# A change to a kernel

A Trainium2 kernel in Tile. Each change is traced through the code before it is run; then its result is given, and at the end why.

## The inputs

From the reference program:

~~~python
D_MODEL = 1024
BATCH = 1
SEQ = 512
DEPTH = 2
GRID_W = 64
CTX_LEN = 256
N_MIXERS = 3
EPS = 1e-6
POOL_WINDOWS = (2, 4, 8, 16)
POOL_GROUPS = 4
POOL_GW = D_MODEL // POOL_GROUPS
HEAD_DIM = 128
N_HEADS = D_MODEL // HEAD_DIM
N_KV_HEADS = N_HEADS // 2
QKV_WIDTH = (N_HEADS + 2 * N_KV_HEADS) * HEAD_DIM
ROPE_BASE = 10000.0
Q_BLOCK = 128
CHUNK = 128
GMLP_HALF = 2 * D_MODEL
GMLP_GROUPS = 8
GMLP_GW = GMLP_HALF // GMLP_GROUPS
D_FF = 4 * D_MODEL
kernel_name = "hybrid_pool_gqa_gmlp_dit_block"
_drawn_inputs = setup_inputs
def setup_inputs(seed: int = 0) -> dict:
    key = jax.random.key(seed)
    ks = jax.random.split(key, 24)
    f32 = jnp.float32
    D = D_MODEL
    nP, nA, nG = n_layers_of(0), n_layers_of(1), n_layers_of(2)
    def nrm(k, shape, s):
        return jax.random.normal(k, shape, f32) * s
    return {
        "x": nrm(ks[0], (BATCH, SEQ, D), 1.0),
        "c": nrm(ks[1], (BATCH, D), 1.0),
        "ctx": nrm(ks[2], (BATCH, CTX_LEN, D), 1.0),
        "c_ctx": nrm(ks[3], (D,), 1.0),
        "ada_w": nrm(ks[4], (DEPTH, D, 6 * D), 0.5 * D ** -0.5),
        "ada_b": nrm(ks[5], (DEPTH, 6 * D), 0.02),
        "norm_g": 1.0 + nrm(ks[6], (DEPTH, 2, D), 0.02),
        "mlp_w1": nrm(ks[7], (DEPTH, D, D_FF), D ** -0.5),
        "mlp_w2": nrm(ks[8], (DEPTH, D_FF, D), D_FF ** -0.5),
        "pool_w": nrm(ks[9], (nP, POOL_GROUPS, POOL_GW, POOL_GW), POOL_GW ** -0.5),
        "pool_scale": 1.0 + nrm(ks[10], (nP, D), 0.02),
        "attn_w_qkv": nrm(ks[11], (nA, D, QKV_WIDTH), D ** -0.5),
        "attn_w_o": nrm(ks[12], (nA, N_HEADS * HEAD_DIM, D), (N_HEADS * HEAD_DIM) ** -0.5),
        "attn_q_g": 1.0 + nrm(ks[13], (nA, HEAD_DIM), 0.02),
        "attn_k_g": 1.0 + nrm(ks[14], (nA, HEAD_DIM), 0.02),
        "gm_w_in": nrm(ks[15], (nG, D, 2 * GMLP_HALF), D ** -0.5),
        "gm_ln_g": 1.0 + nrm(ks[16], (nG, GMLP_HALF), 0.02),
        "gm_ln_b": nrm(ks[17], (nG, GMLP_HALF), 0.02),
        "gm_ws": nrm(ks[18], (nG, GMLP_GROUPS, CHUNK, CHUNK), CHUNK ** -0.5),
        "gm_bs": nrm(ks[19], (nG, GMLP_GROUPS, CHUNK), 0.02),
        "gm_w_out": nrm(ks[20], (nG, GMLP_HALF, D), GMLP_HALF ** -0.5),
        "final_g": 1.0 + nrm(ks[21], (D,), 0.02),
    }
def setup_inputs(seed=0):
    import zlib
    import numpy as np
    out = dict(_drawn_inputs(seed))
    spreads = {}
    factors = {'ctx': 5.938,
     'norm_g': 4.136,
     'pool_scale': 8.0,
     'attn_q_g': 26.809,
     'attn_k_g': 28.134,
     'final_g': 7.471}
    for name, (base, spread) in spreads.items():
        noise = np.random.default_rng([zlib.crc32(name.encode()), seed]).standard_normal(out[name].shape)
        drawn = base * np.exp(spread * noise) if base else spread * noise
        out[name] = __import__('jax').numpy.asarray(drawn.astype(out[name].dtype))
    for name, factor in factors.items():
        out[name] = (out[name] * factor).astype(out[name].dtype)
    return out
~~~

## The kernel

This version passes the check below. Parts that the changes do not touch are left out, as marked.

~~~python
import math
from contextlib import ExitStack
import concourse.bass as bass
import concourse.tile as tile
from concourse import mybir
from concourse._compat import with_exitstack
F32 = mybir.dt.float32
F32R = mybir.dt.float32r
AF = mybir.ActivationFunctionType
ALU = mybir.AluOpType
AX = mybir.AxisListType
P = 128
D = 1024
KT = D // P
SEQ = 512
CTX = 256
T = SEQ + CTX
FF = 4096
CH = 256
NCH = FF // CH
HD = 128
NH = 8
NKV = 4
EPS = 1e-6
WINDOWS = (2, 4, 8, 16)
PAD = 8
PADW = PAD + SEQ + PAD + CTX + PAD
LAT0 = PAD
CTX0 = PAD + SEQ + PAD
GRID_W = 64
PASSES = ((0, 0), (0, 1), (1, 0))
CG = 4
ADA_1 = (0, 2, 4, 5, 6, 1, 7, 3, 8, 9, 10, 11)
STRASSEN_FROM = (5, 4)
BEHIND = 600
@with_exitstack
def dit_block_kernel(ctx: ExitStack, tc: tile.TileContext, xT, cols, adab, adaw, w1, w2, wqkv, wo,
                     poolw, gvec, rope, edge, eye, out):
    nc = tc.nc
    act, dve, pool, pe = nc.scalar, nc.vector, nc.gpsimd, nc.tensor
    def sb(stack, name, bufs):
        return stack.enter_context(tc.tile_pool(name=name, bufs=bufs))
# ... lines 43 to 51 left out
    mm, aux = (ctx.enter_context(tc.tile_pool(name=n, bufs=b, space=bass.MemoryType.PSUM))
# ... lines 53 to 58 left out
    def new(p, shape, dt, tag, bufs=None):
        uid[0] += 1
        kw = {"bufs": bufs} if bufs else {}
        return p.tile(shape, dt, tag=tag, name=f"{tag}{uid[0]}", **kw)
    def ps_mm():
        return new(mm, [P, 1024], F32, "mm")
    def ps_aux():
        return new(aux, [P, 512], F32, "aux")
    def hilo(hi, lo, src, lo_eng=dve):
        act.activation(hi, src, AF.Copy)
        lo_eng.tensor_tensor(lo, src, hi.bitcast(F32), op=ALU.subtract)
    ident = const.tile([P, P], F32, tag="ident", name="ident")
    nc.sync.dma_start(ident, eye)
    pcol = const.tile([P, 8, KT], F32, tag="pcol", name="pcol")
    nc.sync.dma_start(pcol, cols)
    h_lat = big.tile([P, KT, SEQ], F32, tag="h_lat", name="h_lat")
    h_ctx = big.tile([P, KT, CTX], F32, tag="h_ctx", name="h_ctx")
    praw = (praws, [P, 1024], F32, "praw")
    ada_acc = ada_r = None
    edges = pp.tile([P, 4, 2, PAD], F32, tag="edges", name="edges")
# ... lines 79 to 82 left out
    bcol = pp.tile([P, 2, 48], F32, tag="bcol", name="bcol")
# ... lines 84 to 88 left out
    pw = pp.tile([P, KT, 256], F32, tag="pw", name="pw")
# ... lines 90 to 95 left out
    ones_r = const.tile([P, P], F32R, tag="ones", name="ones")
# ... lines 97 to 100 left out
    neghalf = const.tile([P, 8], F32, tag="neghalf", name="neghalf")
    pool.memset(neghalf, -0.5)
    mod = [const.tile([P, 48, 2], F32, tag=f"mod{i}", name=f"mod{i}") for i in range(2)]
    dve.tensor_copy(mod[1], bcol[:, 1].unsqueeze(2).to_broadcast([P, 48, 2]))
    am = [[const.tile([P, KT, 2], F32, tag=f"am{i}{j}", name=f"am{i}{j}") for j in range(2)] for i in range(2)]
    gp = const.tile([P, KT, 2], F32, tag="gp", name="gp")
    s_f = const.tile([P, KT, 2], F32, tag="s_f", name="s_f")
# ... lines 108 to 115 left out
    dve.tensor_copy(s_w[:, :, :2], s_f)
    def load_w(src, lo_eng=dve, ring=None, raw=None):
        t = new(wp, [P, 2, 1024], F32R, "w")
        if raw is None:
            raw = new(*(ring or (raws, [P, 1024], F32, "raw")))
            nc.sync.dma_start(raw, src)
        hilo(t[:, 0], t[:, 1], raw, lo_eng)
        return t
    def a_scale(i, j, k0, k1):
        ns = 1 if i and j else 2
        g = pcol[:, 2 * i + j, k0:k1].unsqueeze(2).to_broadcast([P, k1 - k0, ns])
        s = (1 + 3 * j) * 8
        dve.scalar_tensor_tensor(am[i][j][:, k0:k1, :ns], mod[i][:, s + k0 : s + k1, :ns], 1.0, g, op0=ALU.add, op1=ALU.mult)
    def ada_done(i, b):
        k0 = 4 * (b % 2)
        if b // 2 in (1, 4):
            a_scale(i, b // 2 // 3, k0, k0 + 4)
        if i == 0 and b // 2 == 2:
            g = pcol[:, 4, k0 : k0 + 4].unsqueeze(2).to_broadcast([P, 4, 2])
            dve.tensor_tensor(gp[:, k0 : k0 + 4], mod[0][:, 16 + k0 : 20 + k0], g, op=ALU.mult)
    def ada0_block(b):
        ada0_done(b, ada0_products(b))
    def ada0_products(b):
        ps = ps_aux()
        for u in range(4):
            if (b, u) in ((5, 3), (9, 3)):
                t = new(mc, [P, 1024], F32, "mc")
                nc.sync.dma_start(t, adaw[0, b, u])
            elif b in landing:
                t = landing[b][:, u]
                nc.sync.dma_start(t, adaw[0, b, u])
            elif early:
                t = early.pop(0)
            else:
                t = new(*praw)
                nc.sync.dma_start(t, adaw[0, b, u])
            for kk in range(2):
                kt = 2 * u + kk
                o = kt % CG * (P // CG)
                pe.matmul(ps[o : o + P // CG, :512], s_w[:, kt], t[:, kk * 512 : kk * 512 + 512],
                          start=kt < CG, stop=kt >= KT - CG)
        row = new(sc, [P, 512], F32, "sc")
        act.activation(row, ps[:, :512], AF.Copy)
        return row
    def ada0_done(b, row):
        pt = ps_aux()
        for c in range(4):
            pe.transpose(pt[:, c * P : c * P + P], row[:, c * P : c * P + P], ident)
        tmp = new(sm, [P, 4, 2], F32, "sm8")
        sums = pt.rearrange("p (c j s) -> p c s j", c=4, j=CG)[:, :, :2]
        dve.tensor_reduce(tmp, sums, axis=AX.X, op=ALU.add)
        bias = bcol[:, 0, 4 * b : 4 * b + 4].unsqueeze(2).to_broadcast([P, 4, 2])
        dve.tensor_tensor(mod[0][:, 4 * b : 4 * b + 4], tmp, bias, op=ALU.add)
        ada_done(0, b)
    def ada1_block(b):
# ... lines 171 to 186 left out
        for s in streams:
            r = ada_r
            hilo(r[0], r[1], acc[:, s])
            ps = ps_aux()
            for x in range(2):
                pe.matmul(ps, ones_r, r[x], start=x == 0, stop=x == 1)
            row = new(sc, [1, 512], F32, "sc")
            act.activation(row, ps[:1], AF.Copy)
            rows.append(row)
        yield
        for s, row in zip(streams, rows):
            pt = ps_aux()
            for c in range(4):
                pe.transpose(pt[:, c : c + 1], row[:, c * P : c * P + P], ident[:1, :1])
            x = mod[1][:, 4 * b : 4 * b + 4, s]
            dve.tensor_tensor(x, pt[:, :4], x, op=ALU.add)
        ada_done(1, b)
    def hs(k0, k1, c0, n):
        if c0 < SEQ:
            return h_lat[:, k0:k1, c0 : c0 + n]
        return h_ctx[:, k0:k1, c0 - SEQ : c0 - SEQ + n]
    def new_m(name, ctx_too=True):
        parts = [[big.tile([P, KT, SEQ], F32R, tag=t, name=f"{name}_{t}") for t in ("m_hi", "m_lo")]]
        if ctx_too:
            parts.append([[mc.tile([P, 4, CTX], F32R, tag="mc", name=f"{name}_c{x}{i}") for i in range(2)] for x in range(2)])
        return parts
    def ms(m, x, k, c0, n):
        if c0 < SEQ:
            return m[0][x][:, k, c0 : c0 + n]
        k0, k = (k.start // 4, slice(k.start % 4, (k.stop - 1) % 4 + 1)) if isinstance(k, slice) else (k // 4, k % 4)
        return m[1][x][k0][:, k, c0 - SEQ : c0 - SEQ + n]
    def squares(acc, k, w, c0, n, place=None, eng=dve):
        if acc is None:
            acc = new(accp[0], [P, w, n], F32, accp[1]) if place is None else place
            act.activation(acc, hs(k, k + w, c0, n), AF.Square)
        else:
            sq = new(sc, [P, w, n], F32, "sc")
            act.activation(sq, hs(k, k + w, c0, n), AF.Square)
            eng.tensor_tensor(acc, acc, sq, op=ALU.add)
        return acc
    def all_squares(c0, n, place=None, k1=KT):
        acc, w = None, 512 // n if place is None else place.shape[1]
        for k in range(0, k1, w):
            acc = squares(acc, k, w, c0, n, place)
        return acc
    def rstd_cols(n, accs, ps):
        m = n // P
        sums = [acc[:, j] for acc in accs for j in range(acc.shape[1])]
        for i in range(m):
            for j, x in enumerate(sums):
                pe.matmul(ps[:, i : i + 1], x[:, i * P : i * P + P], ones[:, :1], start=j == 0, stop=j == len(sums) - 1)
        var = new(sm, [P, m], F32, "sm8")
        dve.tensor_scalar(var, ps[:, :m], 1.0 / D, EPS, op0=ALU.mult, op1=ALU.add)
        rr = new(sm, [P, m], F32, "sm8")
        pool.tensor_tensor(rr, var, neghalf[:, :m], op=ALU.pow)
        return rr
    def spread_rstd(n, accs, bank=None):
        ps, o = (ps_aux(), 256) if bank else (ps_mm(), 512)
        rr = rstd_cols(n, accs, ps)
        return spread(rr, n, ps[:, o : o + n])
    def spread(rr, n, ps):
        for i in range(n // P):
            pe.matmul(ps[:, i * P : i * P + P], rr[:, i : i + 1].to_broadcast([P, P]), ident, start=True, stop=True)
        return ps
    def rstd(c0, n, acc=None, place=None, bank=None):
        ps = spread_rstd(n, [all_squares(c0, n) if acc is None else acc], bank)
        rb = new(rbp[0], [P, n], F32, rbp[1]) if place is None else place
        act.activation(rb, ps, AF.Copy)
        return rb
    def modulated(i, j, ranges, m, both=True):
        for k in range(0, KT, 2):
            for c0, n, rb in ranges:
                s = 0 if c0 < SEQ else 1
                w = 512 // n
                for k0 in range(k, k + 2, w):
                    t = new(sc, [P, w, n], F32, "sc")
                    dve.tensor_tensor(t, hs(k0, k0 + w, c0, n), rb.unsqueeze(1).to_broadcast([P, w, n]), op=ALU.mult)
                    for x in range(w):
                        a, b = am[i][j][:, k0 + x, s : s + 1], mod[i][:, 24 * j + k0 + x, s : s + 1]
                        if not both or (k0 + x) % 2 == 0:
                            act.activation(t[:, x], t[:, x], AF.Identity, scale=a, bias=b)
                        else:
                            dve.tensor_scalar(t[:, x], t[:, x], a, b, op0=ALU.mult, op1=ALU.add)
                    hilo(ms(m, 0, slice(k0, k0 + w), c0, n), ms(m, 1, slice(k0, k0 + w), c0, n), t)
            yield
    def norm_steps(i, j, c0, n, m, acc=None, place=None, bank=None):
        rb = rstd(c0, n, acc, place, bank)
        yield
        yield from modulated(i, j, [(c0, n, rb)], m)
    def step(steps):
        while steps:
            try:
                next(steps[0])
                return
            except StopIteration:
                steps.pop(0)
    def run(*steps):
        steps = list(steps)
        while steps:
            step(steps)
    def add_gated(dt, ps, gate, c0, n):
        s = 0 if c0 < SEQ else 1
        h = hs(dt, dt + 1, c0, n)[:, 0]
        dve.scalar_tensor_tensor(h, ps, gate[:, dt, s : s + 1], h, op0=ALU.mult, op1=ALU.add)
    def blocks_of(ranges):
        for c0, n in ranges:
            while n > 0:
                k = min(n, 512 - c0 % 512)
                yield c0, k
                c0, n = c0 + k, n - k
    def m1_chunk(ws, outs, m, groups):
        n = max(c + n for rs in groups for c, n in rs)
        pss = []
        for _ in range(0, len(ws), 1024 // n):
            ps = ps_mm()
            pss.extend(ps[:, i * n : i * n + n] for i in range(1024 // n))
        for ranges in groups:
            for w, ps in zip(ws, pss):
                for k in range(KT):
                    for wx in range(2):
                        lhs = w[:, wx, k * P : k * P + P]
                        for ax in range(2 - wx):
                            for c0, cn in blocks_of(ranges):
                                pe.matmul(ps[:, c0 : c0 + cn], lhs, ms(m, ax, k, c0, cn),
                                          start=k + wx + ax == 0, stop=k == KT - 1 and wx == 1)
        m1_done(outs, pss)
    def m1_done(outs, pss):
        for a, ps in zip(outs, pss):
            n = ps.shape[1]
            r = new(rp, [P, T], F32, "r")[:, :n]
            act.activation(r, ps, AF.Relu)
            hi = a[:, 0, :n]
            act.activation(hi, r, AF.Square)
            act.activation(r, r, AF.Square)
            dve.tensor_tensor(a[:, 1, :n], r, hi.bitcast(F32), op=ALU.subtract)
    def strassen_inputs(m, xs, tmp, cuts):
        def quarter(i, j):
            return [m[0][x][:, 4 * i : 4 * i + 4, 256 * j : 256 * j + 256] for x in range(2)]
        def total(dst, a, b, op):
            s, e = (new(tmp[0], [P, 4, 256], F32, tmp[1]) for _ in range(2))
            with tc.high_priority(offset=-BEHIND):
                for o, x in ((s, 0), (e, 1)):
                    dve.tensor_tensor(o, a[x].bitcast(F32), b[x].bitcast(F32), op=op)
                dve.tensor_tensor(s, s, e, op=ALU.add)
                hilo(dst[0], dst[1], s)
        b11, b12, b21, b22 = (quarter(i, j) for i in range(2) for j in range(2))
        b7, b6, b1 = ([t[:, x] for x in range(2)] for t in xs)
        sums = ((b7, b21, b22, ALU.add), (b6, b11, b12, ALU.add), (b1, b11, b22, ALU.add),
                (b12, b12, b22, ALU.subtract), (b21, b21, b11, ALU.subtract))
        def steps(todo):
            for x in todo:
                total(*x)
                yield
        return (b22, b12, b21, b11, b7, b6, b1), [steps(sums[i:j]) for i, j in zip((0,) + cuts, cuts + (5,))]
    def m1_strassen(raw, inputs, a, op, m=None):
        op = op()
        a11, a12, a21, a22 = (raw[:, i, 512 * j : 512 * j + 512] for i in range(2) for j in range(2))
        ps, px, py = ps_mm(), ps_aux(), ps_aux()
        places = [ps[:, i * 256 : i * 256 + 256] for i in range(4)] + [px[:, :256], px[:, 256:], py[:, :256]]
        parts = [(a11, a12, ALU.add, -1), (a11, None, None, 1), (a22, None, None, 1), (a21, a22, ALU.add, -1),
                 (a12, a22, ALU.subtract, 1), (a21, a11, ALU.subtract, 1), (a11, a22, ALU.add, 1)]
        if m:
            parts += [(a12, None, None, 1), (a21, None, None, 1)]
        got = []
        for n, (x, y, how, sign) in enumerate(parts):
            w = op(n)
            got.append(w)
            if y is not None:
                t = new(sc, [P, 512], F32, "sc")
                pool.tensor_tensor(t, x, y, op=how)
                x = t
            if sign > 0:
                hilo(w[:, 0], w[:, 1], x, pool if n == 6 else dve)
            else:
                act.activation(w[:, 0], x, AF.Copy, scale=-1.0)
                dve.scalar_tensor_tensor(w[:, 1], x, -1.0, w[:, 0].bitcast(F32), op0=ALU.mult, op1=ALU.subtract)
            if n < 7:
                for k in range(4):
                    for wx in range(2):
                        for ax in range(2 - wx):
                            pe.matmul(places[n], w[:, wx, k * P : k * P + P], inputs[n][ax][:, k],
                                      start=k + wx + ax == 0, stop=k == 3 and wx == 1)
        q = ps.rearrange("p (q n) -> p q n", q=4)
        t = new(sc, [P, 2, 256], F32, "sc")
        act.activation(t, q[:, 0::3], AF.Copy)
        c, d = (new(rp, [P, T], F32, "r")[:, :512].rearrange("p (q n) -> p q n", q=2) for _ in range(2))
        dve.tensor_tensor(c, q[:, 1:3], t, op=ALU.subtract)
        for i in range(2):
            dve.tensor_tensor(d[:, i], q[:, 2 - i], t[:, i], op=ALU.add)
        dve.tensor_tensor(d, d, px.rearrange("p (q n) -> p q n", q=2), op=ALU.add)
        dve.tensor_tensor(d, d, py[:, :256].unsqueeze(1).to_broadcast([P, 2, 256]), op=ALU.add)
        blocks = a.rearrange("p t x (b n) -> p (t x b) n", n=256)
        todo = [(c, c, 1, 5), (d, d, 0, 7)]
        if m:
            pc = ps_aux()
            for t, ws in enumerate(((got[1], got[7]), (got[8], got[2]))):
                for k in range(KT):
                    for wx in range(2):
                        for ax in range(2 - wx):
                            pe.matmul(pc[:, t * 256 : t * 256 + 256], ws[k // 4][:, wx, k % 4 * P : k % 4 * P + P],
                                      ms(m, ax, k, SEQ, CTX), start=k + wx + ax == 0, stop=k == KT - 1 and wx == 1)
            todo.append((new(sc, [P, 2, 256], F32, "sc"), pc.rearrange("p (q n) -> p q n", q=2), 2, 6))
        for r, src, o, stride in todo:
            hi, lo = (blocks[:, o + x : o + x + stride + 1 : stride] for x in (0, 3))
            act.activation(r, src, AF.Relu)
            act.activation(hi, r, AF.Square)
            act.activation(r, r, AF.Square)
            dve.tensor_tensor(lo, r, hi.bitcast(F32), op=ALU.subtract)
    beside = []
    def m2_chunk(ws, a, gate, ranges, side=None, start=(), at=6, each=None):
        blocks = list(blocks_of(ranges))
        for dt in range(KT):
            if dt in (4, 7):
                step(beside)
            if side is not None:
                if dt == at:
                    side.extend(start)
                step(side)
            if dt % 4 < 2:
                ps = ps_mm()
                places = [ps[:, c0 % SEQ + i * SEQ : c0 % SEQ + i * SEQ + n] for i, (c0, n) in enumerate(blocks)]
            else:
                places = [ps_aux()[:, :n] for _, n in blocks]
            for t in range(2):
                for wx in range(2):
                    lhs = ws[t][:, wx, dt * P : dt * P + P]
                    for ax in range(2 - wx):
                        for ps, (c0, n) in zip(places, blocks):
                            pe.matmul(ps, lhs, a[:, t, ax, c0 : c0 + n], start=t + wx + ax == 0,
                                      stop=t == 1 and wx == 1)
            for ps, (c0, n) in zip(places, blocks):
                add_gated(dt, ps, gate, c0, n)
            if each:
                each(dt)
    def mlp(i, m, total, last, first=None, between=None, ahead=None, strassen=None, acts=(), ws=()):
        gate = mod[i][:, 40:48]
        prev, acts, sides = None, list(acts), []
        for c in range(NCH):
            w2s = ()
            if prev is not None and 5 <= c < NCH - 1:
                w2s = [load_w(w2[i, 2 * c - 2 + t]) for t in range(2)]
            if not acts:
                several = 2 if first and c == 0 else 1
                acts = [new(ap_, [P, 2, 2, T], F32R, "act") for _ in range(several)]
                if strassen and c > 1 and c >= strassen[0]:
                    raw = strassen[2]()
                    for t in range(2):
                        nc.sync.dma_start(raw[:, t], w1[i, 2 * c + t])
                    m1_strassen(raw, inputs, acts[0], strassen[3], m if total > SEQ else None)
                    ws = ()
                else:
                    ws = ws or [load_w(w1[i, 2 * c + t]) for t in range(2 * several)]
                outs = [a[:, t] for a in acts for t in range(2)]
                if not ws:
                    pass
                elif several > 1:
                    m1_chunk(ws, outs, m, first)
                else:
# ... lines 445 to 455 left out
            if prev is not None:
                side = [sides.pop(0)] if sides else []
                m2_chunk(w2s or [load_w(w2[i, 2 * c - 2 + t]) for t in range(2)], prev, gate, [(0, total)], side)
                run(*side)
            prev = a
        wa, wb = ([load_w(w2[i, 2 * c + t]) for t in range(2)] for c in (NCH - 2, NCH - 1))
        (rng, each, after), rest = last[0], last[1:]
        m2_chunk(wa, prev, gate, [rng])
# ... lines 464 to 468 left out
        after = ()
# ... lines 470 to 474 left out
    bands = pp.tile([P, 4, 3, P + 2 * PAD], F32, tag="bands", name="bands")
    steps = [pp.tile([P, P + 4 * PAD], F32, tag=f"step{i}", name=f"step{i}") for i in range(3)]
    for z in (0, P + 2 * PAD):
        pool.memset(steps[0][:, z : z + 2 * PAD], 0.0)
    dve.tensor_copy(steps[0][:, 2 * PAD : 2 * PAD + P], ident)
    cur, lo_, hi_ = steps[0], 0, P + 4 * PAD
# ... lines 481 to 494 left out
                dve.scalar_tensor_tensor(dst, src, 1.0 / win, steps[0][:, o : o + dst.shape[1]], op0=ALU.mult, op1=ALU.subtract)
    segs = ((0, 0, SEQ), (1, SEQ, CTX))
    by_hand = ExitStack()
    by_hand.enter_context(tc.manual_schedule(engines={mybir.EngineType.PE}))
    turned = [big.tile([P, 4, D], F32, tag=t, name=f"turned_{t}") for t in ("m_hi", "m_lo")]
    accs = [None, None]
    for k in range(0, KT, 2):
        for s, c0, n in segs:
            ps = ps_aux() if s else ps_mm()
            for i in range(n // P):
                for kk in range(2):
                    pe.transpose(ps[:, i * 256 + kk * P : i * 256 + kk * P + P], hs(k + kk, k + kk + 1, c0 + i * P, P)[:, 0], ident)
            dst, src = turned[s][:, : n // P, k * P : k * P + 256], ps.rearrange("p (i c) -> p i c", c=256)
            if s:
                dve.tensor_copy(dst, src)
                accs[s] = squares(accs[s], k, 2, c0, n)
            else:
                act.activation(dst, src, AF.Copy)
                for kk in range(2):
                    accs[s] = squares(accs[s], k + kk, 1, c0, n)
    for s, c0, n in segs:
        rr = rstd_cols(n, [accs[s]], ps_aux())
        for i in range(n // P):
            t = turned[s][:, i]
            if i % 2:
                act.activation(t, t, AF.Copy, scale=rr[:, i : i + 1])
            else:
                dve.tensor_scalar(t, t, rr[:, i : i + 1], None, op0=ALU.mult)
    pooled = {}
    def pool_tile(k):
        g = k // 2
        if k % 2:
            places = [ps_aux(), ps_aux()[:, :CTX]]
        else:
            ps = ps_mm()
            places = [ps[:, :SEQ], ps[:, SEQ:T]]
        w = WINDOWS[g] // 2
        for s, c0, n in segs:
            for i in range(n // P):
                e = 1 if i == 0 else 2 if i == n // P - 1 else 0
                a = PAD if e == 1 else PAD + 1 - w
                b = PAD + P if e == 2 else PAD + P + w
                o = i * P - PAD
                pe.matmul(places[s][:, o + a : o + b], turned[s][:, i, k * P : k * P + P], bands[:, g, e, a:b],
                          start=i == 0, stop=i == n // P - 1, skip_group_check=True)
        return k, places
    def scaled(k, places):
        if k % 2 == 0:
            pooled[k // 2] = new(ap_, [P, 2, 2, T], F32R, "act")
        for s, c0, n in segs:
            hi, lo = (pooled[k // 2][:, k % 2, x, c0 : c0 + n] for x in range(2))
            a = am[0][0][:, k, s : s + 1]
            act.activation(hi, places[s], AF.Copy, scale=a)
            dve.scalar_tensor_tensor(lo, places[s], a, hi.bitcast(F32), op0=ALU.mult, op1=ALU.subtract)
    aw = [new(wp, [P, KT, 256], F32R, "w") for _ in range(2)]
    for k in range(0, KT, 4):
        hilo(aw[0][:, k : k + 4], aw[1][:, k : k + 4], pw[:, k : k + 4])
    accs = [None, None]
    def mix(dt):
        ps = ps_mm()
        for n, (kc, (wx, ax)) in enumerate((kc, p) for kc in range(2) for p in PASSES):
            lhs = aw[wx][:, dt // 2 * 2 + kc, dt % 2 * P : dt % 2 * P + P]
            for s, c0, w in segs:
                pe.matmul(ps[:, c0 : c0 + w], lhs, pooled[dt // 2][:, kc, ax, c0 : c0 + w], start=n == 0, stop=n == 5)
        return ps
    tails = []
    def mixed(dt, ps):
        for s, c0, n in segs:
            add_gated(dt, ps[:, c0 : c0 + n], gp, c0, n)
            if dt < KT - 1:
                accs[s] = squares(accs[s], dt, 1, c0, n, eng=pool)
            else:
                tails.append(new(sc, [P, 1, n], F32, "sc"))
                act.activation(tails[s], hs(dt, dt + 1, c0, n), AF.Square)
    row = ada0_products(2)
    tile0 = pool_tile(0)
    ada0_done(2, row)
    scaled(*tile0)
    scaled(*pool_tile(1))
    row = ada0_products(4)
    scaled(*pool_tile(2))
    ada0_done(4, row)
    scaled(*pool_tile(3))
    for dt in range(8):
        ps = mix(dt)
        if dt == 0:
            row = ada0_products(3)
        elif dt == 3:
            row = ada0_products(5)
        mixed(dt, ps)
        if dt in (1, 2, 3, 4):
            tile = pool_tile(dt + 3)
            if dt == 1:
                ada0_done(3, row)
            elif dt == 3:
                ada0_done(5, row)
            scaled(*tile)
        if dt == 4:
            for b, tag in ((6, "m_hi"), (8, "m_lo")):
                landing[b] = big.tile([P, 4, D], F32, tag=tag, name=f"block{b}")
            ws = [load_w(w1[0, t]) for t in range(2)]
        if dt == 5:
            row = ada0_products(7)
        elif dt == 6:
            ada0_done(7, row)
    row = ada0_products(6)
    by_hand.enter_context(tc.manual_schedule(engines={mybir.EngineType.DVE, mybir.EngineType.Activation}))
    stats = ps_aux()
    rrs = [rstd_cols(n, [accs[s], tails[s]], stats[:, 4 * s : 4 * s + n // P]) for s, _, n in segs]
    ada0_done(6, row)
    row = ada0_products(8)
    rbs = [spread(rrs[s], n, ps_aux()[:, :n]) for s, _, n in segs]
    ada0_done(8, row)
    m = new_m("m")
    units = [u for k in range(0, KT, 2) for u in ((0, k, 1), (0, k + 1, 1), (1, k, 2))]
    act0 = new(ap_, [P, 2, 2, T], F32R, "act")
    pss = [ps_mm()[:, :T] for _ in range(2)]
    held = {}
    def normed(u):
        s, k, w = units[u]
        _, c0, n = segs[s]
        t = held[u] = new(sc, [P, w, n], F32, "sc")
        if s:
            dve.tensor_tensor(t, hs(k, k + w, c0, n), rbs[s].unsqueeze(1).to_broadcast([P, w, n]), op=ALU.mult)
        else:
            dve.scalar_tensor_tensor(t[:, 0], hs(k, k + 1, c0, n)[:, 0], am[0][1][:, k, :1], rbs[s], op0=ALU.mult, op1=ALU.mult)
    def moved(u):
        s, k, w = units[u]
        _, c0, n = segs[s]
        t, hi = held[u], ms(m, 0, slice(k, k + w), c0, n)
        if s:
            for x in range(w):
                act.activation(t[:, x], t[:, x], AF.Identity, scale=am[0][1][:, k + x, 1:2], bias=mod[0][:, 24 + k + x, 1:2])
            act.activation(hi, t, AF.Copy)
        else:
            act.activation(hi, t, AF.Identity, bias=mod[0][:, 24 + k, :1])
    def used(u):
        s, k0, w = units[u]
        _, c0, n = segs[s]
        k = slice(k0, k0 + w)
        t, hi, lo = held.pop(u), ms(m, 0, k, c0, n).bitcast(F32), ms(m, 1, k, c0, n)
        if s:
            dve.tensor_tensor(lo, t, hi, op=ALU.subtract)
        else:
            dve.scalar_tensor_tensor(lo, t, mod[0][:, 24 + k0, :1], hi, op0=ALU.add, op1=ALU.subtract)
        for k in range(k0, k0 + w):
            for wt, ps in zip(ws, pss):
                for wx in range(2):
                    for ax in range(2 - wx):
                        pe.matmul(ps[:, c0 : c0 + n], wt[:, wx, k * P : k * P + P], ms(m, ax, k, c0, n),
                                  start=k + wx + ax == 0, stop=k == KT - 1 and wx == 1)
    for u in range(len(units) + 2):
        if u < len(units):
            normed(u)
        if 0 < u <= len(units):
            moved(u - 1)
        if u > 1:
            used(u - 2)
        if u == 1:
            last = ada0_products(9)
        elif u == 3:
            ada0_done(9, last)
    ws = [load_w(w1[0, 2 + t]) for t in range(2)]
    by_hand.close()
    m1_done([act0[:, t] for t in range(2)], pss)
    def rest_of_shift():
        rest = s_w[:, :, :2]
        dve.tensor_tensor(rest, mod[0][:, :KT], mod[0][:, :KT], op=ALU.subtract)
        ps = ps_aux()
        for kc in range(2):
            for g in range(4):
                o = g * (P // CG)
                pe.matmul(ps[o : o + P // CG, :256], s_w[:, 2 * g + kc], pw[:, 2 * g + kc], start=kc == 0, stop=kc == 1)
        row = new(sc, [P, 256], F32, "sc")
        act.activation(row, ps[:, :256], AF.Copy)
        pt = ps_aux()
        for d in range(2):
            pe.transpose(pt[:, d * P : d * P + P], row[:, d * P : d * P + P], ident)
        left = new(sm, [P, 4, 2, 2], F32, "sm16", 2)
        dve.tensor_tensor(left, pt[:, :256].rearrange("p (d g s) -> p g d s", d=2, g=4)[:, :, :, :2],
                          gp.rearrange("p (g d) s -> p g d s", d=2), op=ALU.mult)
        for k in range(KT):
# ... lines 677 to 679 left out
    def between0(c):
        if c == 0:
            ada0_block(10)
            ada0_block(11)
        if c == 1:
            ada0_block(0)
            ada0_block(1)
            rest_of_shift()
        if 2 <= c < 14:
            beside.append(ada1_block(ADA_1[c - 2]))
            step(beside)
    parts = {}
    def lazy_m(name, ctx_too):
        if name not in parts:
            parts[name] = new_m(name, ctx_too)
        return parts[name]
    spot = {}
    def to_attn(c0, n):
        def place():
            if c0 not in spot:
                if c0 == SEQ:
                    spot[c0] = new(mc, [P, 2, 2, n], F32, "mc")
                else:
                    t = new(ap_, [P, 4, 2, n], F32, "act")
                    spot[0], spot[256] = t[:, :2], t[:, 2:]
            return spot[c0]
        def each(dt):
            if dt % 2:
                squares(place()[:, 0] if dt > 1 else None, dt - 1, 2, c0, n, place()[:, 0])
        def after():
            yield from norm_steps(1, 0, c0, n, lazy_m("a", True), place()[:, 0], place()[:, 1, 0])
# ... lines 711 to 713 left out
    def strassen0(m):
# ... lines 715 to 718 left out
        xs = [xsp.tile([P, 2, 4, 256], F32R, tag=f"xs{i}", name=f"xs0{i}") for i in range(3)]
        praw = (raws, [P, 1024], F32, "raw")
        ada_acc = new(mc, [P, 2, 512], F32, "mc")
        ada_r = [xsp.tile([P, 512], F32R, tag=f"ada{x}", name=f"ada{x}") for x in range(2)]
        def op():
            got = {}
            def tile_of(n):
                for key, pair in (("a", (1, 2)), ("b", (7, 8))):
                    if n in pair:
                        if key not in got:
                            got[key] = new(wp, [P, 2, 2, 512], F32R, "w")
                        return got[key][:, n - pair[0]]
                return new(opp, [P, 2, 512], F32R, "op")
            return tile_of
        return STRASSEN_FROM[0], strassen_inputs(m, xs, (opp, "op"), (0, 1, 3)), lambda: new(rawp, [P, 2, 1024], F32, "pair"), op
    norm = mlp(0, m, T, last, between=between0, strassen=strassen0, acts=[act0], ws=ws, ahead=lambda: kws.extend(load_w(wqkv[u]) for u in range(2)))
    am_ = lazy_m("a", True)
    scope.close()
# ... lines 737 to 739 left out
    kk = kvp.tile([P, 2, NKV, T], F32R, tag="k", name="k")
    v = kvp.tile([P, 2, 6, NKV * HD], F32R, tag="v", name="v")
    tabs = big.tile([P, 4, 4, HD], F32, tag="h_ctx", name="tabs")
    scale = HD ** -0.5
    def project(ws, ps, width, tt):
        for k in range(KT):
            u, o = k * width // 1024, k * width % 1024
            for ax in range(2):
                lhs = ms(am_, ax, k, tt * P, P)
                for wx in range(2 - ax):
                    pe.matmul(ps, lhs, ws[u][:, wx, o : o + width], start=k + ax + wx == 0, stop=k == KT - 1 and ax == 1)
    def inv_rms(x, n):
        sq = new(sc, [P, n, HD], F32, "sc")
        ss = new(sm, [P, n], F32, "sm8")
        for i in range(n):
            act.activation(sq[:, i], x[:, i], AF.Square, accum_out=ss[:, i : i + 1])
        dve.tensor_scalar(ss, ss, 1.0 / HD, EPS, op0=ALU.mult, op1=ALU.add)
        rr = new(sm, [P, n], F32, "rr", 4)
        pool.tensor_tensor(rr, ss, neghalf[:, :n], op=ALU.pow)
        return rr
    def rotated(ps, kind, t0, t, h):
        x = new(sc, [P, t, h, HD], F32, "sc")
        y = new(sc, [P, t, h, HD], F32, "sc")
        cos, sin = (tabs[:, 2 * kind + i, t0 : t0 + t] for i in range(2))
        p = ps.rearrange("p (t h c) -> p t h c", t=t, h=h)
        dve.tensor_tensor(x, p, cos.unsqueeze(2).to_broadcast([P, t, h, HD]), op=ALU.mult)
        for i, o in ((0, 64), (64, 0)):
            dve.tensor_tensor(y[:, :, :, i : i + 64], p[:, :, :, o : o + 64],
                              sin[:, :, i : i + 64].unsqueeze(2).to_broadcast([P, t, h, 64]), op=ALU.mult)
        dve.tensor_tensor(x, x, y, op=ALU.add)
        return x
    def k_tile(ws, tt):
# ... lines 772 to 786 left out
        hi, lo = (kk[:, i, :, tt * P : tt * P + P] for i in range(2))
        hilo(hi, lo, pt.rearrange("p (h t) -> p h t", h=NKV))
    def v_tile(ws, tt):
        ps = ps_aux()
        project(ws, ps, NKV * HD, tt)
        hilo(v[:, 0, tt], v[:, 1, tt], ps)
    def q_steps(ws, half, key):
        ps = ps_aux()
# ... lines 795 to 798 left out
        sr = new(sm, [P, 2, 4], F32, "sr", 4)
        pool.tensor_scalar(sr[:, 0], rr, scale, None, op0=ALU.mult)
        pool.tensor_scalar(sr[:, 1], rr, -scale, None, op0=ALU.mult)
        x = rotated(ps, 0, 2 * half, 2, 2)
        yield
# ... lines 804 to 807 left out
        q = new(mc, [P, 2, 2, 256], F32R, "mc")
        hilo(q[:, 0], q[:, 1], pt.rearrange("p (h t) -> p h t", h=2))
        qs[key] = (q, sr)
    def scores(g, half, i, st):
        j, qq = i // 2, i % 2
        q, sr = qs[g, half]
        c = 2 * qq + j
        ps = ps_mm()
        for n, (qx, kx) in enumerate(PASSES):
            lhs = q[:, qx, j, qq * P : qq * P + P]
            pe.matmul(ps[:, :SEQ], lhs, kk[:, kx, g, :SEQ], start=n == 0, stop=n == 2)
            pe.matmul(ps[:, SEQ:T], lhs, kk[:, kx, g, SEQ:], start=n == 0, stop=n == 2)
        mx = new(sm, [P, 1], F32, "mx")
        dve.tensor_reduce(mx, ps[:, :T], axis=AX.X, op=ALU.max)
        nb = new(sm, [P, 1], F32, "nb")
        dve.tensor_tensor(nb, mx, sr[:, 1, c : c + 1], op=ALU.mult)
        pr = new(rp, [P, T], F32, "r")
        rs = new(sm, [P, 1], F32, "rs")
        act.activation(pr, ps[:, :T], AF.Exp, scale=sr[:, 0, c : c + 1], bias=nb, accum_out=rs)
        ri = new(sm, [P, 1], F32, "ri")
        dve.reciprocal(ri, rs)
        dve.tensor_scalar(pr, pr, ri, None, op0=ALU.mult)
        st[i] = pr
    def turn(i, st):
        if i % 2 == 0:
            st["pT", i // 2] = new(ap_, [P, 2, 6, 256], F32R, "act")
        pT, pr, qq = st["pT", i // 2], st.pop(i), i % 2
        for b in range(2):
            pt = ps_aux()
            for k in range(3):
                o = (3 * b + k) * P
                pe.transpose(pt[:, k * P : k * P + P], pr[:, o : o + P], ident)
            hi, lo = (pT[:, x, 3 * b : 3 * b + 3, qq * P : qq * P + P] for x in range(2))
            hilo(hi, lo, pt[:, : 3 * P].rearrange("p (k q) -> p k q", k=3))
    def values(g, j, st):
        if j == 0:
            st["o"] = new(mc, [P, 2, 2, 256], F32R, "mc")
        o, pT = st["o"], st.pop(("pT", j))
        po = ps_aux()
        for px in range(2):
            for k in range(6):
                for vx in range(2 - px):
                    pe.matmul(po[:, :256], v[:, vx, k, g * HD : g * HD + HD], pT[:, px, k],
                              start=k + vx + px == 0, stop=k == 5 and px == 1)
        hilo(o[:, 0, j], o[:, 1, j], po[:, :256])
    def out_steps(half, o, ws, after):
        c0 = half * 256
        for dt in range(KT):
            ps = ps_aux()
            for ax in range(2):
                for j in range(2):
                    for wx in range(2 - ax):
                        pe.matmul(ps[:, :256], ws[j][:, wx, dt * P : dt * P + P], o[:, ax, j],
                                  start=j + wx + ax == 0, stop=j == 1 and ax == 1)
            add_gated(dt, ps[:, :256], mod[1][:, 16:24], c0, 256)
            if dt % 3 == 2:
                yield
        if after:
            yield
            yield from after(c0, 256)
    def to_mlp(c0, n):
        return norm_steps(1, 1, c0, n, lazy_m("m2", False), bank=c0 > 0)
    TILES = (4, 5, 0, 1, 2, 3)
    ws = kws + [load_w(wqkv[u]) for u in range(2, 4)]
    angles = new(raws, [P, 2, 4, HD], F32, "raw")
    nc.sync.dma_start(angles, rope)
    grow = new(raws, [P, 4, HD], F32, "raw")
    nc.sync.dma_start(grow, gvec)
    gk = const.tile([P, HD], F32, tag="gk", name="gk")
    nc.sync.dma_start(gk, gvec[:, 2])
    for x in (2, 3, 0, 1):
        dve.tensor_tensor(tabs[:, x], angles[:, x % 2], grow[:, x].unsqueeze(1).to_broadcast([P, 4, HD]), op=ALU.mult)
    def q_fill(g, ws):
        return [q_steps(ws, half, (g, half)) for half in range(2)]
    qs = {}
    ks = [k_tile(ws, tt) for tt in TILES]
    for n, x in enumerate(ks):
        next(x)
        if n > 1:
            run(ks[n - 2])
        next(x)
        for _ in range(1 + 2 * (n > 0)):
            step(norm)
    run(ks[4])
    prev = ks[5]
    fill = q_fill(0, [load_w(wqkv[8 + u]) for u in range(2)])
    ws = []
    for n in range(2):
        next(fill[n])
        next(fill[n])
        run(prev)
        next(fill[n])
        prev = fill[n]
        ws.extend(load_w(wqkv[4 + 2 * n + u]) for u in range(2))
    st, late, pend, wos = {}, [], [], None
    for n, tt in enumerate(TILES):
        v_tile(ws, tt)
        run(prev)
        if n in (2, 4):
            scores(0, 0, n // 2 - 1, st)
    fill = []
    for n in range(8 * NKV):
        g, half, i = n // 8, n // 4 % 2, n % 4
        if i == 0 and half == 0 and g + 1 < NKV:
            fill = q_fill(g + 1, [load_w(wqkv[8 + 2 * (g + 1) + u], pool) for u in range(2)])
        if 0 < n < 8 * NKV - 1:
            scores((n + 1) // 8, (n + 1) // 4 % 2, (n + 1) % 4, st)
        if i < 2 or g == NKV - 1:
            step(late)
            step(late)
        elif i == 2:
            step(fill[:1])
            step(fill[:1])
        if i == 1 and n > 1:
            run(*prev)
        if half == 0 and i == 1:
            wos = [load_w(wo[2 * g + j], (dve, pool)[j]) for j in range(2)]
        if pend:
            pend.pop()()
        turn(i, st)
        def pair_done(g=g, half=half, i=i, ws=wos):
            values(g, i // 2, st)
            if i == 3:
                late.append(out_steps(half, st["o"], ws, to_mlp if g == NKV - 1 else None))
        if i % 2:
            pend.append(pair_done)
        if i == 3:
            prev, fill = fill[:1], fill[1:]
    pend.pop()()
    run(*late)
    scope.close()
    scope = ExitStack()
    accp, rbp = (sb(scope, "ss", 2), "ss"), (rp, "r")
    fin = sb(scope, "fin", 2)
    xsp = sb(scope, "xs", 1)
    def strassen1(m):
        def op():
            spare = new(big, [P, 2, 2, 512], F32R, "h_ctx")
            return lambda n: new(mc, [P, 2, 512], F32R, "mc") if n < 5 else spare[:, n - 5]
        xs = [xsp.tile([P, 2, 4, 256], F32R, tag=f"xs{i}", name=f"xs{i}") for i in range(3)]
        return STRASSEN_FROM[1], strassen_inputs(m, xs, (mc, "mc"), (1, 3)), lambda: new(fin, [P, 2, 1024], F32, "fin"), op
    def finish(c0, n):
        got = {}
        def each(dt):
            if dt == 0:
                got["t"] = new(fin, [P, KT, n], F32, "fin")
            got["acc"] = squares(got.get("acc"), dt, 1, c0, n)
        def after():
            rb, t, eng = spread_rstd(n, [got["acc"]]), got["t"], dve
            for k in range(KT):
                act.activation(t[:, k], hs(k, k + 1, c0, n)[:, 0], AF.Copy, scale=pcol[:, 5, k : k + 1])
            if c0 == 0:
                src, rb, eng = rb, new(rp, [P, n], F32, "r"), pool
                act.activation(rb, src, AF.Copy)
            for k in range(0, KT, 2):
                eng.tensor_tensor(t[:, k : k + 2], t[:, k : k + 2], rb.unsqueeze(1).to_broadcast([P, 2, n]), op=ALU.mult)
                nc.sync.dma_start(out[:, k : k + 2, c0 : c0 + n], t[:, k : k + 2])
                yield
        return (c0, n), each, after()
    run(*mlp(1, lazy_m("m2", False), SEQ, [finish(0, 256), finish(256, 256)], first=[[(0, 256)], [(256, 256)]], strassen=strassen1))
    scope.close()
def _col(a):
    import numpy as np
    a = np.asarray(a)
    return np.moveaxis(a.reshape(a.shape[:-1] + (a.shape[-1] // P, P)), -1, 0)
def _halves(a):
    return a.reshape(a.shape[:-1] + (-1, 2, 2, 32)).swapaxes(-3, -2).reshape(a.shape)
def arrays_of(inputs):
    import numpy as np
    x, ctx = np.asarray(inputs["x"])[0], np.asarray(inputs["ctx"])[0]
    xt = np.concatenate([x, ctx], 0).T.reshape(KT, P, T).transpose(1, 0, 2)
    ng = np.asarray(inputs["norm_g"])
    cols = np.stack([ng[0, 0], ng[0, 1], ng[1, 0], ng[1, 1], np.asarray(inputs["pool_scale"])[0],
                     np.asarray(inputs["final_g"]), np.asarray(inputs["c"])[0], np.asarray(inputs["c_ctx"])])
    adaw = np.asarray(inputs["ada_w"]).reshape(2, 4, 2, P, 12, 512).transpose(0, 4, 1, 3, 2, 5).reshape(2, 12, 4, P, 1024)
    w1 = np.asarray(inputs["mlp_w1"]).reshape(2, KT, P, FF // P, P).transpose(0, 3, 2, 1, 4).reshape(2, FF // P, P, D)
    w2 = np.asarray(inputs["mlp_w2"]).reshape(2, FF // P, P, D)
    wq = np.asarray(inputs["attn_w_qkv"])[0]
    wq = np.concatenate([_halves(wq[:, : D + 512]), wq[:, D + 512 :]], 1)
    units = []
    for o, width in [(D, 512), (D + 512, 512)] + [(256 * g, 256) for g in range(NKV)]:
        n = 1024 // width
        w = wq[:, o : o + width].reshape(KT // n, n, P, width).transpose(0, 2, 1, 3)
        units.extend(w.reshape(KT // n, P, 1024))
    wg = np.stack(units)
    wo = np.asarray(inputs["attn_w_o"])[0].reshape(NH, HD, D)
    pw = np.asarray(inputs["pool_w"])[0].reshape(4, 2, P, 256).transpose(2, 0, 1, 3).reshape(P, 2048)
    qg, kg = (_halves(np.asarray(inputs[n])[0]) for n in ("attn_q_g", "attn_k_g"))
    gvec = np.broadcast_to(np.stack([qg, np.roll(qg, 64), kg, np.roll(kg, 64)]), (P, 4, HD))
    half = HD // 2
    f = np.float32
    inv = np.power(f(10000.0), -np.arange(0, half, 2, dtype=f) / f(half), dtype=f)
    pos = np.arange(SEQ)
    ang = [(pos // GRID_W).astype(f)[:, None] * inv, (pos % GRID_W).astype(f)[:, None] * inv]
    cos = np.concatenate([np.cos(a) for a in ang for _ in range(2)], 1)
    sin = np.concatenate([s * np.sin(a) for a in ang for s in (f(-1), f(1))], 1)
    rope = _halves(np.stack([cos, sin])).reshape(2, 4, P, HD).transpose(2, 0, 1, 3)
    edge = np.ones((4, 2, PAD), f)
    for g, w in enumerate(WINDOWS):
        for i in range(PAD):
            edge[g, 0, i] = w / min(w, i + w // 2)
            edge[g, 1, i] = w / min(w, PAD - i + w // 2)
    edge = np.broadcast_to(edge, (P, 4, 2, PAD))
    got = [xt, _col(cols), _col(inputs["ada_b"]), adaw, w1, w2, wg, wo, pw, gvec, rope, edge, np.eye(P, dtype=f)]
    return [np.ascontiguousarray(a, dtype=f) for a in got]
def kernel(**inputs):
# ... lines 1014 to 1018 left out
    for i, a in enumerate(arrays_of(inputs)):
        named[f"in_{i}_dram"] = a
        args.append(nc.dram_tensor(f"in_{i}_dram", a.shape, F32, kind="ExternalInput").ap())
    args.append(nc.dram_tensor("out_0_dram", (P, KT, SEQ), F32, kind="ExternalOutput").ap())
# ... lines 1023 to 1028 left out
~~~

## The check

Each version is built for the chip and then run in the instruction-level simulator with its race detector on. The run must end, and the outputs must be finite and agree with the reference within bounds. A version can fail by a data race, a semaphore race, a deadlock, NaN or inf, wrong values, a read of memory that it has not written, or a refusal by the build. The simulator fills memory that was never written with NaN and refuses most reads of bytes that still belong to an earlier tile. Tile gives a tile its slot at its first write; tiles of one tag take their slots in the order in which the code first writes them, while other ready work may be reordered; a deadlock over slots is found when the kernel is built.

## Change 1, to the kernel above

~~~diff
--- before.py
+++ after.py
@@ -339,7 +339,7 @@
                 yield
         return (b22, b12, b21, b11, b7, b6, b1), [steps(sums[i:j]) for i, j in zip((0,) + cuts, cuts + (5,))]
     def m1_strassen(raw, inputs, a, op, m=None):
-        op = op()
+        op, eng = op(), pool if m else dve
         a11, a12, a21, a22 = (raw[:, i, 512 * j : 512 * j + 512] for i in range(2) for j in range(2))
         ps, px, py = ps_mm(), ps_aux(), ps_aux()
         places = [ps[:, i * 256 : i * 256 + 256] for i in range(4)] + [px[:, :256], px[:, 256:], py[:, :256]]
@@ -353,10 +353,10 @@
             got.append(w)
             if y is not None:
                 t = new(sc, [P, 512], F32, "sc")
-                pool.tensor_tensor(t, x, y, op=how)
+                eng.tensor_tensor(t, x, y, op=how)
                 x = t
             if sign > 0:
-                hilo(w[:, 0], w[:, 1], x, pool if n == 6 else dve)
+                hilo(w[:, 0], w[:, 1], x, eng if n == 6 else dve)
             else:
                 act.activation(w[:, 0], x, AF.Copy, scale=-1.0)
                 dve.scalar_tensor_tensor(w[:, 1], x, -1.0, w[:, 0].bitcast(F32), op0=ALU.mult, op1=ALU.subtract)
@@ -577,18 +577,15 @@
     scaled(*pool_tile(3))
     for dt in range(8):
         ps = mix(dt)
-        if dt == 0:
-            row = ada0_products(3)
-        elif dt == 3:
-            row = ada0_products(5)
+        if dt in (0, 3):
+            row = ada0_products(3 + 2 * (dt > 0))
         mixed(dt, ps)
+        if dt == 1:
+            ada0_done(3, row)
+        elif dt == 4:
+            ada0_done(5, row)
         if dt in (1, 2, 3, 4):
-            tile = pool_tile(dt + 3)
-            if dt == 1:
-                ada0_done(3, row)
-            elif dt == 3:
-                ada0_done(5, row)
-            scaled(*tile)
+            scaled(*pool_tile(dt + 3))
         if dt == 4:
             for b, tag in ((6, "m_hi"), (8, "m_lo")):
                 landing[b] = big.tile([P, 4, D], F32, tag=tag, name=f"block{b}")
@@ -909,7 +906,7 @@
     for n in range(8 * NKV):
         g, half, i = n // 8, n // 4 % 2, n % 4
         if i == 0 and half == 0 and g + 1 < NKV:
-            fill = q_fill(g + 1, [load_w(wqkv[8 + 2 * (g + 1) + u], pool) for u in range(2)])
+            fill = q_fill(g + 1, [load_w(wqkv[8 + 2 * (g + 1) + u]) for u in range(2)])
         if 0 < n < 8 * NKV - 1:
             scores((n + 1) // 8, (n + 1) // 4 % 2, (n + 1) % 4, st)
         if i < 2 or g == NKV - 1:
@@ -921,7 +918,7 @@
         if i == 1 and n > 1:
             run(*prev)
         if half == 0 and i == 1:
-            wos = [load_w(wo[2 * g + j], (dve, pool)[j]) for j in range(2)]
+            wos = [load_w(wo[2 * g + j]) for j in range(2)]
         if pend:
             pend.pop()()
         turn(i, st)
~~~

### Trace

1. The diff, hunk by hunk.
 - Hunk 1: `m1_strassen` gains `eng`, which is `pool` when `m` is given and `dve` otherwise.
 - Hunk 2: the operand sums into `t` (tag "sc") and the low half of operand 6 go to `eng`.
 - Hunk 3: in the `mix` loop `ada0_products(3)` and `(5)` are folded into one condition. `ada0_done(3, row)` moves ahead of `pool_tile(4)` at dt 1. `ada0_done(5, row)` moves from dt 3 to dt 4. The places touched are the "aux" banks, tag "sc" for `row`, tag "sm8", `mod[0]`, `am[0][0]` and `gp`.
 - Hunk 4: the q weights' `load_w` uses the default `dve` in place of `pool`.
 - Hunk 5: both `wo` loads use `dve`.

2. Hunk 1, engine choice. The caller passes `m if total > SEQ else None`. Layer 0 runs with `total` = T = 768, so `eng` is `pool`, as before. Layer 1 runs with `total` = SEQ = 512, so `eng` is `dve`. `m` is a list with one or two parts, hence truthy when it is passed. Layer 0 is therefore unchanged.

3. Hunk 2, legality in layer 1. `x` and `y` are 512-column slices of `raw`, F32 in SBUF, and `t` is `[P, 512]` F32 in SBUF. All start at partition 0, so the two SBUF inputs share a quadrant and the vector engine's hang condition does not arise. At n = 6, `hilo(w[:, 0], w[:, 1], x, dve)` first has the scalar engine write `w[:, 0]`, then has `dve` subtract `hi.bitcast(F32)` from `x`. That is the same form that n = 1 and n = 2 already take.

4. Could the move of seven small sums onto one queue form a slot cycle in layer 1? Per trip, `t` is written by `dve`, read by the scalar engine, and read again by `dve` for the low half. The low half follows the sum it needs, and the matmuls of trip n wait only for that trip's `w`. The traced order is a sum, its split, then its products, and no trip holds its `t` past its own split. Vector-engine work in this order waits on nothing later than itself, so no cycle appears. The wait from `pool` to `dve` disappears together with its producer, and Tile generates the replacement.

5. Hunk 3 at dt 0. `mix(0)` runs, then `row = ada0_products(3 + 2 * False)`, which is block 3. At dt 3 the index is 3 + 2 = 5. The products are the same blocks at the same trips as before.

6. Hunk 3 at dt 1. `mixed(1)` reads `gp[:, 1]`. The row of block 3 is then turned by `ada0_done(3, row)`. In `ada_done`, b // 2 = 1 and k0 = 4 give `a_scale(0, 0, 4, 8)`, which writes `am[0][0][:, 4:8]`. After that, `scaled(*pool_tile(4))` reads `am[0][0][:, 4]`. The write is traced ahead of the read. The PE order becomes four transposes into an aux tile, then `pool_tile(4)` into an mm tile. The tags differ, and the aux tile is drained by the `tensor_reduce` without needing anything from `pool_tile(4)`. This move leaves a complete chain.

7. Hunk 3, slots for block 5's row. `row` is an "sc" tile created at dt 3 and read at dt 4. Between them `mixed(3)` and `mixed(4)` create two "sc" tiles each, where formerly only `mixed(3)` did. Each `sq` is released after its own add, so the longer life of `row` takes one slot out of circulation for one more trip. The `bufs` of "sc" sits in left-out lines, so nothing finer is claimed.

8. Hunk 3, who needs block 5? In `ada_done(0, 5)`, k0 = 4 * (5 % 2) = 4 and b // 2 = 2, so the line
 `dve.tensor_tensor(gp[:, k0 : k0 + 4], mod[0][:, 16 + k0 : 20 + k0], g, op=ALU.mult)`
 writes `gp[:, 4:8]` from `mod[0][:, 20:24]`. Block 4 gives k0 = 0 and writes `gp[:, 0:4]`, and that happens before the loop through `ada0_done(4, row)`. The printed lines write `gp` nowhere else.

9. The reads of `gp` by trip: `mixed(dt, ps)` calls `add_gated(dt, ps[:, c0 : c0 + n], gp, c0, n)`, whose scalar operand is `gate[:, dt, s : s + 1]`.
 - dt 0: reads `gp[:, 0]`, written by block 4.
 - dt 3: reads `gp[:, 3]`, written by block 4. Block 5's products are issued here, but its bias add and `gp` product are no longer.
 - dt 4: `mix(4)`, then `mixed(4, ps)` reads `gp[:, 4, 0]` and `gp[:, 4, 1]`. Only afterwards does `elif dt == 4: ada0_done(5, row)` write `gp[:, 4:8]`.
 - dt 7: reads `gp[:, 7]`, written by then.

10. Can scheduling rescue the read at dt 4? At this point `manual_schedule` names only PE, so vector work may be reordered while ready. Dependencies, though, follow the traced program: the write of `gp[:, 4:8]` comes after the read of `gp[:, 4]` and so is ordered behind it as a write after read. No schedule lets the new value reach that read. The old code placed `ada0_done(5, row)` at dt 3, one trip ahead of it.

11. What lies in `gp[:, 4]` at that moment? `gp` is a tile of the `const` pool allocated near the start. Its first write is block 4's `gp[:, 0:4]`. The 32 bytes per partition of `gp[:, 4:8]` have no printed writer before dt 4. Lines 108 to 115 are left out and are not guessed at. With unwritten bytes filled with NaN, `scalar_tensor_tensor` takes an unwritten scalar; were that read let through, `h_lat[:, 4]` and `h_ctx[:, 4]` would turn NaN. From there the column squares would spread it to every output.

12. Hunks 4 and 5. `load_w(src)` takes `lo_eng=dve`. `raw` and `hi.bitcast(F32)` are both F32 SBUF tiles at partition 0, which is legal. The low half still depends on the DMA and on the scalar engine's high half. The tags "w" and "raw" are taken in the same order as before. The subtract now sits on the vector queue, but it waits only on its own load and on the release of an older "w" pair, which PE frees. Vector work may be reordered while ready here, so these hunks add load and likely no cycle.

13. Weighing. Hunks 1, 2, 4 and 5 are engine moves that hold up, and the dt 1 reordering holds up. The dt 4 placement is a certain fault on every schedule: `gp[:, 4]` is consumed one statement before its only printed writer. The first thing met should be the read of memory never written. The NaN in `h` would follow only if that read were let through, and is the runner-up label. Forecast: the version is expected to fail on the unwritten read.

Verdict before the run: it reads memory that it has not written, or goes out of bounds (chance of passing: 3 in 100).

### Result

The version read memory that it had not written, or went out of bounds.

~~~text
RuntimeError: Attempt to read data for sbuf tensor gp_141 (id: 28) accessed memory that's uninitialized
~~~

## Trying a fix

Steps 9 and 11 found this fault. The tensor gp_141 (id 28) in the message is the tile `gp`, numbers its own labels; the uninitialized bytes are `gp[:, 4]`, read by `mixed(4, ps)`. Block 5 must be finished at dt 3, as its row is ready there.

~~~diff
--- before.py
+++ after.py
@@ -583,5 +583,5 @@
         if dt == 1:
             ada0_done(3, row)
-        elif dt == 4:
+        elif dt == 3:
             ada0_done(5, row)
         if dt in (1, 2, 3, 4):
~~~

`ada0_done(5, row)` now writes `gp[:, 4:8]` after `mixed(3, ps)` and before `mixed(4, ps)`, so trips 4 to 7 read written columns. Its four transposes precede `pool_tile(6)`, which takes an mm bank, the same shape as the kept move at dt 1. The remaining risk is a second fault behind the first; no printed line shows one. Chance of passing: 92 in 100.

The patched version passed the check.

The run confirms that finishing block 5 before `mixed(4, ps)` cures the unwritten read; the patched version was not run on a chip. It gives up only the move of `ada0_done(5, row)` to dt 4 and keeps the new order at dt 3. "takes an mm bank" is loose to the point of false: an mm tile is `[P, 1024]` F32, two banks. "must be finished at dt 3" is too strict: any place after `ada0_products(5)` and before `mixed(4, ps)` puts the write ahead of the read. The engine hunks passed together, none alone.

## Why change 1 failed

A value must be written before the traced read of it, because Tile keeps a read ahead of a write traced later. The rule follows from the code, and the message confirms the unwritten read. A chip would be harmed too (not run): it would multiply the mixer output of tile 4 by whatever those bytes held, so `h_lat[:, 4]` and `h_ctx[:, 4]` would be wrong.

The trace in hindsight. The forecast of the trace was right. Steps 8 and 9 decided it: the writer's column range 4 to 8 set against the trip that first reads column 4. Step 4 is false in "seven small sums": of the seven entries in `parts` with `m` None, two have `None` as second operand, so five sums are formed. Its "wait only for that trip's `w`" is false too: the same matmuls also read `inputs[n]`, which `strassen_inputs` makes partly on the vector engine. Nothing in the verdict rests on either. Step 7 left the slots of "sc" open and step 11 left open the unseen lines 108 to 115. The message settles that nothing had written the bytes read. It names the tile and not the columns; that they are in `gp[:, 4]` follows from the printed lines, and the patch that passed bears it out. The failing version was built and reached the simulator, so the longer life of `row` past `mixed(4)` made no deadlock over slots. The patched version reads `row` at dt 3, before `mixed(4)`, so it does not test that longer life, but it keeps every engine move and so clears those, taken together, in the check.

To carry over. When a step that fills part of a shared coefficient tile is moved across loop trips, compute the exact columns it writes and find the first trip that reads one of them, including reads made through a parameter such as `gate`.
